# A change to a kernel

A Trainium2 kernel in Tile. Each change is traced through the code before it is run; then its result is given, and at the end why.

## The inputs

From the reference program:

~~~python
D_MODEL = 1024
BATCH = 1
SEQ = 256
DEPTH = 2
DEC_BATCH = 8
DEC_SEQ = 8
PAST_LEN = 2048
PAGE_SIZE = 128
N_META = 16
GLA_HEADS = 4
GLA_DK = D_MODEL // 2 // GLA_HEADS
GLA_DV = D_MODEL // GLA_HEADS
GLA_KEY = GLA_HEADS * GLA_DK
GLA_VAL = GLA_HEADS * GLA_DV
GATE_RANK = 16
GATE_TAU = 16.0
CHUNK = 64
CONV_CH = D_MODEL
CONV_WIDTH = 31
D_FF = 2816
EPS = 1e-6
SPLITS = (GLA_KEY, GLA_KEY, GLA_VAL, GLA_VAL, GATE_RANK, 2 * CONV_CH, D_MODEL, D_MODEL)
D_IN = GLA_KEY * 2 + GLA_VAL * 2 + GATE_RANK + 2 * CONV_CH + 2 * D_MODEL
kernel_name = "gla_conformer_conv_macaron_decode_step"
_first_inputs = setup_inputs
_narrow_inputs = setup_inputs
~~~

The reference program's inputs, by name, type and shape:

~~~text
x_prompt: float32 [1, 256, 1024]
x_sample: float32 [8, 8, 1024]
state_gla: float32 [2, 8, 4, 128, 256]
cache_conv: float32 [2, 8, 30, 1024]
meta_tokens: float32 [16, 1024]
norm_ffn1: float32 [2, 1024]
w_ffn1_gate: float32 [2, 1024, 2816]
w_ffn1_up: float32 [2, 1024, 2816]
w_ffn1_down: float32 [2, 2816, 1024]
norm_mix: float32 [2, 1024]
w_in: float32 [2, 1024, 7184]
w_decay_up: float32 [2, 16, 512]
b_decay: float32 [2, 512]
gla_norm: float32 [2, 1024]
w_dw: float32 [2, 31, 1024]
b_dw: float32 [2, 1024]
conv_norm: float32 [2, 1024]
w_pw: float32 [2, 1024, 1024]
w_out: float32 [2, 1024, 1024]
norm_ffn2: float32 [2, 1024]
w_ffn2_gate: float32 [2, 1024, 2816]
w_ffn2_up: float32 [2, 1024, 2816]
w_ffn2_down: float32 [2, 2816, 1024]
norm_final: float32 [1024]
~~~

## The kernel

This version passes the check below.

~~~python
from contextlib import ExitStack
import numpy as np
import concourse.bass as bass
import concourse.tile as tile
from concourse import mybir
from concourse._compat import with_exitstack
F32 = mybir.dt.float32
F32R = mybir.dt.float32r
U32 = mybir.dt.uint32
AF = mybir.ActivationFunctionType
ALU = mybir.AluOpType
D = 1024
KB = D // 128
DEPTH = 2
META = 16
SEQ = 256
NS = 8
LS = 8
NSAMP = NS * LS
T = SEQ + NSAMP + META
TY = SEQ + NSAMP
TP = 384
PROMPT = META + SEQ
FF = 2816
FB = FF // 128
HEADS = 4
DK = 128
DV = 256
RANK = 16
TAPS = 31
HIST = TAPS - 1
EPS = 1e-6
TAU = 16.0
UP = HIST + PROMPT
US = HIST + LS
UW = UP + NS * US
CHUNK = 128
HALF = CHUNK // 2
NCH = SEQ // CHUNK
O_Q, O_K, O_V, O_G, O_LR = 0, 512, 1024, 2048, 3072
O_A = O_LR + RANK
O_GA = O_A + D
O_MA = O_GA + D
O_MB = O_MA + D
V_F1, V_MIX, V_GLA, V_CN, V_F2, V_BDW = 0, 16, 32, 48, 64, 80
V_FIN = 96
V_DW = 104
NV = V_DW + DEPTH * KB * TAPS
C_ID = 0
C_SEQ = 128
C_CUM = C_SEQ + NS
TAIL = NSAMP + META
N_CUM = 2 * CHUNK + 2 * TAIL
NC_CONST = C_CUM + N_CUM
V_WIDTH = (352, 344, 344)
V_OFF = (0, 336, 680)
def weight_plan():
    plan = []
    for l in range(DEPTH):
        plan += [("gu", l, 1, i) for i in range(2 * FB)]
        plan += [("dn", l, 1, i) for i in range(4 * KB)]
        plan += [("glu", l, 0, i) for i in range(6)]
        plan += [("v", l, O_V, i) for i in range(12)]
        plan += [("glu", l, 0, i) for i in range(6, 2 * KB)]
        plan += [("in", l, O_Q, i) for i in range(4)]
        plan += [("in", l, O_K, i) for i in range(4)]
        plan += [("in", l, O_G, i) for i in range(8)]
        plan += [("in", l, O_MA, i) for i in range(8)]
        plan += [("in", l, O_MB, i) for i in range(8)]
        plan += [("pw", l, 0, i) for i in range(8)]
        plan += [("out", l, 0, i) for i in range(8)]
        plan += [("gu", l, 2, i) for i in range(2 * FB)]
        plan += [("dn", l, 2, i) for i in range(4 * KB)]
    return plan
DN_CUT = (0, 6, 11, 17, 22)
def piece_shape(kind, i):
    if kind == "dn":
        return DN_CUT[i % 4 + 1] - DN_CUT[i % 4], 128
    if kind == "v":
        return KB // 4, V_WIDTH[i // 4]
    return KB, 128
class Clocked:
    def __init__(self, eng, add):
        self.eng = eng
        self.add = add
    def __getattr__(self, name):
        fn = getattr(self.eng, name)
        def call(*args, **kw):
            out = kw["out"] if "out" in kw else args[0]
            n = 1
            for x in out.shape[1:]:
                n *= x
            self.add(n * {"reciprocal": 6.25}.get(name, 1.04) + 110.0)
            return fn(*args, **kw)
        return call
@with_exitstack
def trunk_kernel(ctx, tc, wts, x_in, vecs, consts, masks, wdecay, cache, state,
                 y_out, sp_out, ss_out, u_out):
    nc = tc.nc
    PE, ACT, POOL, SP = nc.tensor, nc.scalar, nc.gpsimd, nc.sync
    clock = {"pe": 0.0, "dve": 0.0}
    def dve_time(t):
        clock["dve"] += t
    DVE = Clocked(nc.vector, dve_time)
    def mm(out, a, b, start, stop):
        n = 1
        for x in b.shape[1:]:
            n *= x
        clock["pe"] += (n / 2.4 + 2.5) * (4 if b.dtype == F32 else 1)
        PE.matmul(out, a, b, start=start, stop=stop)
    cst = ctx.enter_context(tc.tile_pool(name="cst", bufs=1))
    wpool = ctx.enter_context(tc.tile_pool(name="wts", bufs=2))
    tmp = ctx.enter_context(tc.tile_pool(name="tmp", bufs=2))
    psum = ctx.enter_context(tc.tile_pool(name="psum", bufs=4, space=bass.MemoryType.PSUM))
    h = cst.tile([128, KB, T], F32, name="h")
    xh = cst.tile([128, KB, TP], F32R, name="xh")
    xl = cst.tile([128, KB, TP], F32R, name="xl")
    u = cst.tile([128, KB, UW], F32, name="u")
    vec = cst.tile([128, NV], F32, name="vec")
    con = cst.tile([128, NC_CONST], F32, name="con")
    msk = cst.tile([128, 3 * 128], U32, name="msk")
    ones_d = cst.tile([128, 128], F32, name="ones_d")
    ones_v = cst.tile([128, 128], F32, name="ones_v")
    eps = cst.tile([128, 1], F32, name="eps")
    one = cst.tile([128, 1], F32, name="one")
    scratch = cst.tile([128, 1], F32, name="scratch")
    probs = [cst.tile([128, 3, 128], F32, name=f"probs{i}") for i in range(2)]
    ident = con[:, C_ID:C_ID + 128]
    seqm = con[:, C_SEQ:C_SEQ + NS]
    def vcol(base, l, b, n=KB):
        return vec[:, base + l * n + b:base + l * n + b + 1]
    def bank(name, tag="mm", bufs=4):
        return psum.tile([128, 512], F32, tag=tag, name=name, bufs=bufs)
    def row(name, bufs=2, dt=F32):
        return tmp.tile([128, T], dt, tag=name, name=name, bufs=bufs)
    def grp(g):
        return slice(g * 128, (g + 1) * 128)
    class Weights:
        RAW = 4
        SPLIT = 5
        LEAD = 3
        def __init__(self):
            self.plan = weight_plan()
            self.raw = {}
            self.hl = {}
            self.loaded = 0
            self.split_to = 0
            self.at = -1
            self.off = [0]
            for kind, _, _, i in self.plan:
                nk, nw = piece_shape(kind, i)
                self.off.append(self.off[-1] + 128 * nk * nw)
        def load(self, upto):
            while self.loaded <= min(upto, len(self.plan) - 1):
                i = self.loaded
                nk, nw = piece_shape(self.plan[i][0], self.plan[i][3])
                t = wpool.tile([128, 1024], F32, tag="raw", name=f"raw{i}", bufs=self.RAW)
                SP.dma_start(t[:, :nk * nw], wts[self.off[i]:self.off[i + 1]].rearrange("(p c) -> p c", p=128))
                self.raw[i] = t
                self.loaded += 1
        def split(self, upto):
            while self.split_to <= min(upto, len(self.plan) - 1):
                i = self.split_to
                kind = self.plan[i][0]
                nk, nw = piece_shape(kind, self.plan[i][3])
                self.load(i)
                raw = self.raw.pop(i)[:, :nk * nw]
                wh = wpool.tile([128, 1024], F32R, tag="wh", name=f"wh{i}", bufs=self.SPLIT)
                wl = wpool.tile([128, 1024], F32R, tag="wl", name=f"wl{i}", bufs=self.SPLIT)
                ACT.copy(wh[:, :nk * nw], raw)
                eng = DVE if kind in ("gu", "dn", "out") else POOL
                eng.tensor_tensor(out=wl[:, :nk * nw], in0=raw, in1=wh[:, :nk * nw].bitcast(F32), op=ALU.subtract)
                self.hl[i] = [t[:, :nk * nw].rearrange("p (k c) -> p k c", k=nk) for t in (wh, wl)]
                self.split_to += 1
        def use(self, kind):
            self.at += 1
            i = self.at
            assert self.plan[i][0] == kind, (self.plan[i], kind)
            self.split(i + self.LEAD)
            self.load(self.split_to + self.RAW - 1)
            return self.hl.pop(i)
    W = Weights()
    tasks = []
    filler = [None]
    def fill():
        if filler[0] is not None and clock["dve"] + 7000.0 < clock["pe"]:
            if next(filler[0], 0) == 0:
                filler[0] = None
    def tick():
        task = tasks.pop(0) if tasks else None
        if task is not None:
            task()
        fill()
    def mm3(out, w, a, k, start, stop, n, wk=None):
        wk = k if wk is None else wk
        wh, wl = w[0][:, wk], w[1][:, wk]
        ah, al = a[0][:, k, 0:n], a[1][:, k, 0:n]
        mm(out[:, 0:n], wh, ah, start, False)
        mm(out[:, 0:n], wh, al, False, False)
        mm(out[:, 0:n], wl, ah, False, stop)
    X = (xh, xl)
    def proj(out, w, a, n=T):
        for k in range(KB):
            mm3(out, w, a, k, k == 0, k == KB - 1, n)
            tick()
    def proj_pair(o0, o1, w0, w1, a, n=T, ready=KB - 1):
        for o, w in ((o0, w0), (o1, w1)):
            for k in range(ready):
                mm3(o, w, a, k, k == 0, False, n)
        for k in range(ready, KB):
            for o, w in ((o0, w0), (o1, w1)):
                mm3(o, w, a, k, False, k == KB - 1, n)
    class Norm:
        def __init__(self):
            self.sum = None
            self.last = None
        def add(self, src, n=T, eng=POOL):
            if self.sum is None:
                self.sum = tmp.tile([128, TP], F32, tag="ssum", name="ssum", bufs=2)
                POOL.memset(self.sum[:, n:TP], 0.0)
                ACT.activation(self.sum[:, 0:n], src, AF.Square)
            else:
                sq = row("sq", bufs=2)
                ACT.activation(sq[:, 0:n], src, AF.Square)
                eng.tensor_tensor(out=self.sum[:, 0:n], in0=self.sum[:, 0:n], in1=sq[:, 0:n], op=ALU.add)
        def rstd(self, ones, n=T):
            return self.inverse(self.mean_sqrt(ones, n), n)
        def add_last(self, src, n=T):
            self.last = row("sq", bufs=2)
            ACT.activation(self.last[:, 0:n], src, AF.Square)
        def mean_sqrt(self, ones, n=T):
            ps = bank("nrm", "aux", 2)
            mm(ps[:, 0:n], ones, self.sum[:, 0:n], True, self.last is None)
            if self.last is not None:
                mm(ps[:, 0:n], ones, self.last[:, 0:n], False, True)
            sd = row("sd", bufs=1)
            ACT.activation(sd[:, 0:n], ps[:, 0:n], AF.Sqrt, bias=eps)
            return sd
        def inverse(self, sd, n=T):
            r = row("rstd", bufs=2)
            DVE.reciprocal(r[:, 0:n], sd[:, 0:n])
            return r
    def emit_x(b, gcol, norm, n=T, add=True):
        src = h[:, b, 0:n]
        ACT.activation(xh[:, b, 0:n], src, AF.Identity, scale=gcol)
        DVE.scalar_tensor_tensor(out=xl[:, b, 0:n], in0=src, scalar=gcol, in1=xh[:, b, 0:n].bitcast(F32),
                                 op0=ALU.mult, op1=ALU.subtract)
        if add:
            norm.add(src, n)
    def ffn(norm, next_block, n=T, ready=KB - 1, aside=None):
        rstd = None
        with tc.tile_pool(name="ffn", bufs=1, reuse_waits="tile") as fp:
            ah = fp.tile([128, FB, T], F32R, name="act_hi")
            al = fp.tile([128, FB, T], F32R, name="act_lo")
            for j in range(FB):
                pg = bank("pg", *(("mm", 4), ("cv", 1))[j % 3 == 2])
                pu = bank("pu", *(("mm", 4), ("cs", 1))[j % 3 == 2])
                w0 = W.use("gu")
                if j == 8 and aside is not None:
                    aside()
                if j == 0:
                    w1 = W.use("gu")
                    proj_pair(pg, pu, w0, w1, X, n, ready)
                    rstd = norm.rstd(ones_d, n)
                else:
                    proj(pg, w0, X, n)
                DVE.tensor_tensor(out=pg[:, 0:n], in0=pg[:, 0:n], in1=rstd[:, 0:n], op=ALU.mult)
                s = row("gate", bufs=2)
                ACT.activation(s[:, 0:n], pg[:, 0:n], AF.Silu)
                if j:
                    w1 = W.use("gu")
                    proj(pu, w1, X, n)
                DVE.tensor_tensor(out=pu[:, 0:n], in0=pu[:, 0:n], in1=rstd[:, 0:n], op=ALU.mult)
                DVE.tensor_tensor(out=pu[:, 0:n], in0=pu[:, 0:n], in1=s[:, 0:n], op=ALU.mult)
                ACT.copy(ah[:, j, 0:n], pu[:, 0:n])
                DVE.tensor_tensor(out=al[:, j, 0:n], in0=pu[:, 0:n], in1=ah[:, j, 0:n].bitcast(F32),
                                  op=ALU.subtract)
            ACT.activation(scratch, eps, AF.Sqrt)
            for m in range(KB):
                pd = bank("pd")
                for q in range(4):
                    w = W.use("dn")
                    for k in range(DN_CUT[q], DN_CUT[q + 1]):
                        mm3(pd, w, (ah, al), k, k == 0, k == FB - 1, n, k - DN_CUT[q])
                DVE.scalar_tensor_tensor(out=h[:, m, 0:n], in0=pd[:, 0:n], scalar=0.5, in1=h[:, m, 0:n],
                                         op0=ALU.mult, op1=ALU.add)
                next_block(m)
    def u_sample(b):
        return u[:, b, UP:UW].rearrange("p (s w) -> p s w", s=NS)
    def mixer(l, norm, next_block):
        last = l == DEPTH - 1
        n = TY if last else T
        skip = META if last else 0
        clock["pe"] = clock["dve"] = 0.0
        mx, gl, kx = ExitStack(), ExitStack(), ExitStack()
        mp = mx.enter_context(tc.tile_pool(name="mix", bufs=1, reuse_waits="tile"))
        gp = gl.enter_context(tc.tile_pool(name="gla", bufs=1, reuse_waits="tile"))
        kp = kx.enter_context(tc.tile_pool(name="key", bufs=1, reuse_waits="tile"))
        lah = mp.tile([128, 3, 512], F32R, tag="wg", name="lah")
        lal = mp.tile([128, 3, 512], F32R, tag="sb", name="lal")
        qt = gp.tile([128, HEADS, T], F32, name="qt")
        kt = gp.tile([128, HEADS, TP], F32, name="kt")
        kuT = gp.tile([128, 4, HEADS * DK], F32, name="kuT")
        v = gp.tile([128, 3, HEADS * DV], F32, name="v")
        dec = gp.tile([128, HEADS, 2 * NCH + NS], F32, name="dec")
        rT = gp.tile([128, 3], F32, name="rT")
        alr = kp.tile([128, TP], F32R, name="alr")
        wds = kp.tile([128, 512], F32R, name="wds")
        wdec = kp.tile([128, 512], F32, tag="la", name="wdec", bufs=3)
        wdr = kp.tile([128, 512], F32R, tag="la", name="wdr", bufs=3)
        lr = kp.tile([128, 3, RANK], F32, name="lr")
        la = {}
        cum = kp.tile([128, N_CUM], F32R, name="cum")
        lrs = kp.tile([128, 3, 128], F32, name="lrs")
        ku = kp.tile([128, HEADS, TP], F32, name="ku")
        ACT.dma_start(wdec, wdecay[l])
        for t in (kt, ku):
            POOL.memset(t[:, :, T:TP], 0.0)
        POOL.memset(lrs, 0.0)
        for c in (RANK, 64 + RANK):
            POOL.memset(lrs[:, :, c:c + 1], 1.0)
        ACT.copy(cum, con[:, C_CUM:])
        ACT.copy(wds[0:64], wdec[0:64])
        ACT.copy(wdr[64:128], wdec[64:128])
        POOL.tensor_tensor(out=wds[64:128], in0=wdec[64:128], in1=wdr[64:128].bitcast(F32), op=ALU.subtract)
        POOL.memset(kuT[0:64, 3], 0.0)
        cnorm = Norm()
        ready = [0]
        def conv_gen():
            for b in range(KB):
                while b >= ready[0]:
                    yield 1
                acc = bank("acc", "cv", 1)
                acs = bank("acs", "cs", 1)
                us = u_sample(b)
                accs = acs[:, 0:NSAMP].rearrange("p (s w) -> p s w", s=NS)
                for i in range(TAPS):
                    wcol = vec[:, V_DW + (l * KB + b) * TAPS + i:V_DW + (l * KB + b) * TAPS + i + 1]
                    for o, src in ((acc[:, skip:PROMPT], u[:, b, skip + i:PROMPT + i]), (accs, us[:, :, i:i + LS])):
                        if i == 0:
                            DVE.tensor_scalar(out=o, in0=src, scalar1=wcol, scalar2=vcol(V_BDW, l, b),
                                              op0=ALU.mult, op1=ALU.add)
                        else:
                            DVE.scalar_tensor_tensor(out=o, in0=src, scalar=wcol, in1=o, op0=ALU.mult, op1=ALU.add)
                    if i == TAPS - 1:
                        ACT.copy(u[:, b, 0:SEQ], acc[:, META:PROMPT])
                        ACT.copy(u[:, b, SEQ:TY], acs[:, 0:NSAMP])
                        if not last:
                            ACT.copy(u[:, b, TY:T], acc[:, 0:META])
                        cnorm.add(u[:, b, 0:n], n)
                    yield 1
        conv = conv_gen()
        def decay_lr():
            for c in (0, 64):
                ACT.copy(lrs[:, :, c:c + RANK].bitcast(F32R), lr)
            POOL.tensor_tensor(out=lrs[:, :, 32:32 + RANK], in0=lr, in1=lrs[:, :, 0:RANK], op=ALU.subtract)
        def decay_alr():
            pt = bank("plr", "aux", 2)
            for g in range(3):
                PE.transpose(pt[:, grp(g)], lrs[:, g], ident)
                clock["pe"] += 108.0
            ACT.copy(alr, pt[:, :TP])
        pz = {}
        def decay_z(g):
            pz[g] = bank("pz", *(("aux", 2) if g < 2 else ("mm", 4)))
            mm(pz[g], alr[:, grp(g)], wds, True, True)
            la[g] = kp.tile([128, 512], F32, tag="la", name="la", bufs=3)
            ACT.activation(la[g], pz[g], AF.Abs)
        def decay_exp():
            for g in range(3):
                ACT.activation(la[g], la[g], AF.Exp, scale=-1.0)
        def decay_ln():
            for g in range(3):
                ACT.activation(la[g], la[g], AF.Ln, bias=one)
        def decay_min(g):
            DVE.scalar_tensor_tensor(out=la[g], in0=pz[g], scalar=0.0, in1=la[g], op0=ALU.min, op1=ALU.subtract)
        def decay_split(g):
            ACT.copy(lah[:, g], la[g])
            POOL.tensor_tensor(out=lal[:, g], in0=la[g], in1=lah[:, g].bitcast(F32), op=ALU.subtract)
        def cumulate(out, hd, g):
            hs = slice(hd * DK, (hd + 1) * DK)
            m = cum[:, 0:2 * CHUNK] if g < NCH else cum[:, 2 * CHUNK:N_CUM]
            mm(out, lah[:, g, hs], m, True, False)
            mm(out, lal[:, g, hs], m, False, True)
        def decay_prompt(hd):
            pb = bank("pb", "aux", 2)
            for g in range(NCH):
                cumulate(pb[:, 2 * g * CHUNK:2 * (g + 1) * CHUNK], hd, g)
            v4 = pb.rearrange("p (g x c) -> p g x c", g=NCH, x=2)
            for dst, x, sign in ((qt, 0, 1.0), (kt, 0, -1.0), (ku, 1, 1.0)):
                ACT.activation(dst[:, hd, 0:SEQ].rearrange("p (g c) -> p g c", g=NCH), v4[:, :, x], AF.Exp,
                               scale=sign / TAU)
            ACT.activation(dec[:, hd, 0:2 * NCH], pb[:, CHUNK - 1::CHUNK], AF.Exp, scale=1.0 / TAU)
        def decay_tail(h0):
            pb = bank("pbt", "aux", 2)
            for e in range(2):
                cumulate(pb[:, 2 * e * TAIL:2 * (e + 1) * TAIL], h0 + e, NCH)
            v4 = pb[:, 0:4 * TAIL].rearrange("p (h x c) -> p h x c", h=2, x=2)
            hh = slice(h0, h0 + 2)
            for dst, x, sign in ((qt, 0, 1.0), (kt, 0, -1.0), (ku, 1, 1.0)):
                ACT.activation(dst[:, hh, SEQ:T], v4[:, :, x], AF.Exp, scale=sign / TAU)
            ACT.activation(dec[:, hh, 2 * NCH:], v4[:, :, 0, LS - 1:NSAMP:LS], AF.Exp, scale=1.0 / TAU)
        def decay_end():
            POOL.memset(ku[:, :, CHUNK - 1:SEQ:CHUNK], 1.0)
        def v_proj(i):
            nw = V_WIDTH[i]
            pv = [bank("pv") for _ in range(3)]
            for c in range(4):
                wh, wl = W.use("v")
                for g in range(3):
                    for k in range(2):
                        kk = 2 * c + k
                        mm(pv[g][:, :nw], xh[:, kk, grp(g)], wh[:, k], kk == 0, False)
                        mm(pv[g][:, :nw], xl[:, kk, grp(g)], wh[:, k], False, False)
                        mm(pv[g][:, :nw], xh[:, kk, grp(g)], wl[:, k], False, kk == KB - 1)
                        tick()
            nv = nw - (RANK if i == 0 else 0)
            if i == 0:
                for g in range(3):
                    ACT.activation(lr[:, g], pv[g][:, nv:nw], AF.Identity, scale=rT[:, g:g + 1])
            for g in range(3):
                ACT.activation(v[:, g, V_OFF[i]:V_OFF[i] + nv], pv[g][:, :nv], AF.Identity, scale=rT[:, g:g + 1])
        shared = {}
        def glu_block(j):
            pa, pg = bank("pa"), bank("pga")
            w0 = W.use("glu")
            if j == 0:
                w1 = W.use("glu")
                proj_pair(pg, pa, w0, w1, X)
                shared["rstd"] = norm.rstd(ones_d)
                pt = bank("rT", "aux", 2)
                for g in range(3):
                    mm(pt[:, g:g + 1], norm.sum[:, grp(g)], ones_d[:, 0:1], True, True)
                sT = tmp.tile([128, 3], F32, tag="sT", name="sT", bufs=1)
                ACT.activation(sT, pt[:, 0:3], AF.Sqrt, bias=eps)
                DVE.reciprocal(rT, sT)
            else:
                proj(pg, w0, X)
            DVE.tensor_tensor(out=pg[:, :T], in0=pg[:, :T], in1=shared["rstd"], op=ALU.mult)
            s = row("gate", bufs=2)
            ACT.activation(s, pg[:, :T], AF.Sigmoid)
            if j:
                w1 = W.use("glu")
                proj(pa, w1, X)
            DVE.tensor_tensor(out=pa[:, :T], in0=pa[:, :T], in1=shared["rstd"], op=ALU.mult)
            DVE.tensor_tensor(out=u[:, j, HIST:HIST + META], in0=pa[:, TY:T], in1=s[:, TY:T], op=ALU.mult)
            DVE.tensor_tensor(out=u[:, j, HIST + META:UP], in0=pa[:, :SEQ], in1=s[:, :SEQ], op=ALU.mult)
            DVE.tensor_tensor(
                out=u_sample(j)[:, :, HIST:US],
                in0=pa[:, SEQ:TY].rearrange("p (s w) -> p s w", s=NS),
                in1=s[:, SEQ:TY].rearrange("p (s w) -> p s w", s=NS), op=ALU.mult)
            SP.dma_start(u_out[l, j], u[:, j])
            ready[0] = j + 1
            if j == 0:
                filler[0] = conv
        for j in range(3):
            glu_block(j)
        rstd = shared["rstd"]
        v_proj(0)
        at = {0: decay_lr, 6: decay_alr, 14: decay_exp, 18: decay_ln, 70: decay_end}
        for g in range(3):
            at.update({10 + g: lambda g=g: decay_z(g), 24 + g: lambda g=g: decay_min(g),
                       32 + 2 * g: lambda g=g: decay_split(g)})
        for hd in range(HEADS):
            at[48 + 3 * hd] = lambda hd=hd: decay_prompt(hd)
        at.update({60: lambda: decay_tail(0), 64: lambda: decay_tail(2)})
        tasks.extend([at.get(k) for k in range(71)])
        v_proj(1)
        v_proj(2)
        for j in range(3, KB):
            glu_block(j)
        assert not tasks
        for hd in range(HEADS):
            pq = bank("pq")
            proj(pq, W.use("in"), X, n)
            DVE.scalar_tensor_tensor(out=pq[:, 0:n], in0=pq[:, 0:n], scalar=DK ** -0.5, in1=rstd[:, 0:n],
                                     op0=ALU.mult, op1=ALU.mult)
            DVE.tensor_tensor(out=qt[:, hd, 0:n], in0=pq[:, 0:n], in1=qt[:, hd, 0:n], op=ALU.mult)
        def transposes(hd):
            pt = bank("ptr", "aux", 2)
            for g in range(3):
                PE.transpose(pt[:, grp(g)], ku[:, hd, grp(g)], ident)
                clock["pe"] += 108.0
            hs = slice(hd * DK, (hd + 1) * DK)
            ACT.copy(kuT[:, 0:3, hs], pt[:, :384].rearrange("p (g d) -> p g d", g=3))
            ACT.copy(kuT[64:128, 3, hs], pt[64:128, grp(2)])
        for hd in range(HEADS):
            pk = bank("pk")
            proj(pk, W.use("in"), X)
            DVE.tensor_tensor(out=pk[:, :T], in0=pk[:, :T], in1=rstd, op=ALU.mult)
            DVE.tensor_tensor(out=kt[:, hd, :T], in0=pk[:, :T], in1=kt[:, hd, :T], op=ALU.mult)
            DVE.tensor_tensor(out=ku[:, hd, :T], in0=pk[:, :T], in1=ku[:, hd, :T], op=ALU.mult)
            tasks.extend([None] * (7 if hd else 17) + [lambda hd=hd: transposes(hd)])
        def gate_block(b, fn, dst):
            pg = bank("pgate")
            proj(pg, W.use("in"), X, n)
            DVE.tensor_tensor(out=pg[:, 0:n], in0=pg[:, 0:n], in1=rstd[:, 0:n], op=ALU.mult)
            if dst is not None:
                ACT.activation(dst[:, b, 0:n], pg[:, 0:n], fn)
            else:
                s = row("gate", bufs=2)
                ACT.activation(s[:, 0:n], pg[:, 0:n], fn)
                POOL.tensor_tensor(out=wg[:, b, 0:n], in0=wg[:, b, 0:n], in1=s[:, 0:n], op=ALU.mult)
        wg = mp.tile([128, KB, T], F32, tag="wg", name="wg")
        sb = mp.tile([128, KB, T], F32, tag="sb", name="sb")
        gate_block(0, AF.Silu, wg)
        gate_block(1, AF.Silu, wg)
        gate_block(2, AF.Silu, wg)
        while tasks:
            tick()
        kx.close()
        hp = gl.enter_context(tc.tile_pool(name="heads", bufs=1, reuse_waits="tile"))
        s0 = {}
        def load_s0(i):
            if i < 2 * HEADS:
                t = hp.tile([128, NS // 2, DV], F32, tag="s0", name="s0", bufs=3)
                SP.dma_start(t, state[l, i // 2, i % 2])
                s0[i] = t
        for i in range(3):
            load_s0(i)
        def scores(hd, st):
            ps = bank("sc")
            for g in range(3):
                e = min((g + 1) * 128, n)
                mm(ps[:, g * 128:e], kt[:, hd, grp(g)], qt[:, hd, g * 128:e], True, True)
            DVE.copy_predicated(probs[hd % 2].rearrange("p g c -> p (g c)")[:, :n], msk[:, :n], ps[:, :n])
        def prompt_state(hd, st, part):
            ks = slice(hd * DK, (hd + 1) * DK)
            vs = slice(hd * DV, (hd + 1) * DV)
            pu = bank("upd", "aux", 2)
            if part == 0:
                sp = st["sp"] = hp.tile([128, 2 * NCH, DV], F32, tag="sp", name="sp", bufs=1)
                mm(pu[:, 0:DV], kuT[:, 3, ks], v[:, 2, vs], True, True)
                ACT.activation(sp[:, 0], pu[:, 0:DV], AF.Identity, scale=dec[:, hd, 1:2])
                return
            sp = st["sp"]
            for g in range(NCH):
                mm(pu[:, g * DV:(g + 1) * DV], kuT[:, g, ks], v[:, g, vs], True, True)
            for g in range(NCH):
                if g:
                    ACT.activation(sp[:, 2 * g], sp[:, 2 * g - 1], AF.Identity, scale=dec[:, hd, 2 * g + 1:2 * g + 2])
                DVE.scalar_tensor_tensor(out=sp[:, 2 * g + 1], in0=sp[:, 2 * g], scalar=dec[:, hd, 2 * g:2 * g + 1],
                                         in1=pu[:, g * DV:(g + 1) * DV], op0=ALU.mult, op1=ALU.add)
            SP.dma_start(sp_out[l, hd], sp[:, 2 * NCH - 1])
        def prompt_out(hd, st, vb):
            sp = st["sp"]
            pr = probs[hd % 2]
            o = st["o", vb] = bank("o")
            vs = slice(hd * DV + vb * 128, hd * DV + (vb + 1) * 128)
            ss = slice(vb * 128, (vb + 1) * 128)
            for g in range(NCH):
                mm(o[:, grp(g)], v[:, g, vs], pr[:, g], True, False)
                mm(o[:, grp(g)], sp[:, 2 * g, ss], qt[:, hd, grp(g)], False, True)
            mm(o[:, SEQ:n], v[:, 2, vs], pr[:, 2, 0:n - SEQ], True, False)
        def mask_ku(hd, st):
            km = st["km"] = hp.tile([64, NS, DK], F32, tag="km", name="km", bufs=1)
            src = kuT[0:64, 2, hd * DK:(hd + 1) * DK]
            POOL.tensor_tensor(out=km, in0=src.unsqueeze(1).to_broadcast([64, NS, DK]),
                               in1=seqm[0:64].unsqueeze(2).to_broadcast([64, NS, DK]), op=ALU.mult)
        def sample_out(hd, st, half, vb):
            t = s0[2 * hd + half]
            for i in range(NS // 2):
                s = half * (NS // 2) + i
                cs = slice(SEQ + s * LS, SEQ + (s + 1) * LS)
                mm(st["o", vb][:, cs], t[:, i, vb * 128:(vb + 1) * 128], qt[:, hd, cs], False, s == NS - 1)
        def sample_state(hd, st, p):
            km = st["km"]
            pus = [bank("upds", "aux", 2) for _ in range(2)]
            for e in range(2):
                for half in range(2):
                    s = half * (NS // 2) + 2 * p + e
                    r = slice(32 * half, 32 * half + 32)
                    mm(pus[half][:, e * DV:(e + 1) * DV], km[r, s], v[r, 2, hd * DV:(hd + 1) * DV], True, True)
            for half in range(2):
                t = s0[2 * hd + half]
                for e in range(2):
                    i = 2 * p + e
                    s = half * (NS // 2) + i
                    DVE.scalar_tensor_tensor(out=t[:, i], in0=t[:, i], scalar=dec[:, hd, 2 * NCH + s:2 * NCH + s + 1],
                                             in1=pus[half][:, e * DV:(e + 1) * DV], op0=ALU.mult, op1=ALU.add)
            if p == 1:
                for half in range(2):
                    SP.dma_start(ss_out[l, hd, half], s0.pop(2 * hd + half))
                    load_s0(2 * hd + half + 3)
        def head_evict(hd, st):
            ot = st["ot"] = hp.tile([128, 2, T], F32, tag="ot", name="ot", bufs=1)
            st["n"] = Norm()
            for vb in range(2):
                ACT.copy(ot[:, vb, 0:n], st["o", vb][:, 0:n])
                st["n"].add(ot[:, vb, 0:n], n)
        def head_norm_a(hd, st):
            st["sd"] = st["n"].mean_sqrt(ones_v, n)
        def head_norm_b(hd, st):
            r = st["n"].inverse(st["sd"], n)
            ot = st["ot"]
            for vb in range(2):
                b = 2 * hd + vb
                DVE.scalar_tensor_tensor(out=ot[:, vb, 0:n], in0=ot[:, vb, 0:n], scalar=vcol(V_GLA, l, b),
                                         in1=r[:, 0:n], op0=ALU.mult, op1=ALU.mult)
                POOL.tensor_tensor(out=wg[:, b, 0:n], in0=wg[:, b, 0:n], in1=ot[:, vb, 0:n], op=ALU.mult)
        hs = [{} for _ in range(HEADS)]
        def head_start(hd):
            st = hs[hd]
            return {0: lambda: (scores(hd, st), mask_ku(hd, st)), 1: lambda: prompt_state(hd, st, 0),
                    2: lambda: prompt_state(hd, st, 1)}
        def head_tasks(hd):
            st = hs[hd]
            at = {
                0: lambda: prompt_out(hd, st, 0),
                3: lambda: prompt_out(hd, st, 1),
                7: lambda: sample_out(hd, st, 0, 0),
                9: lambda: sample_out(hd, st, 0, 1),
                11: lambda: sample_out(hd, st, 1, 0),
                13: lambda: (sample_out(hd, st, 1, 1), head_evict(hd, st)),
                15: lambda: sample_state(hd, st, 0),
                18: lambda: sample_state(hd, st, 1),
            }
            if hd:
                at[5] = lambda: head_norm_a(hd - 1, hs[hd - 1])
                at[10] = lambda: head_norm_b(hd - 1, hs[hd - 1])
            if hd + 1 < HEADS:
                at.update({21 + k: f for k, f in head_start(hd + 1).items()})
            else:
                at[23] = lambda: head_norm_a(hd, st)
                at[28] = lambda: head_norm_b(hd, st)
            return [at.get(k) for k in range(29)]
        at = head_start(0)
        tasks.extend([at.get(k) for k in range(9)])
        for hd in range(HEADS):
            tasks.extend(head_tasks(hd))
        for b in range(3, KB):
            gate_block(b, AF.Silu, wg)
        for b in range(KB):
            gate_block(b, AF.Sigmoid, None)
        cn = {}
        def conv_norm_a():
            cn["sd"] = cnorm.mean_sqrt(ones_d, n)
        def conv_norm_b():
            cn["r"] = cnorm.inverse(cn["sd"], n)
        def conv_scale(b):
            cb = u[:, b, 0:n]
            DVE.scalar_tensor_tensor(out=cb, in0=cb, scalar=vcol(V_CN, l, b), in1=cn["r"][:, 0:n],
                                     op0=ALU.mult, op1=ALU.mult)
        def conv_act():
            for b in range(KB):
                ACT.activation(u[:, b, 0:n], u[:, b, 0:n], AF.Silu)
        def conv_split(b):
            cb = u[:, b, 0:n]
            ACT.copy(cn["ch"][:, b, 0:n], cb)
            DVE.tensor_tensor(out=cn["cl"][:, b, 0:n], in0=cb, in1=cn["ch"][:, b, 0:n].bitcast(F32), op=ALU.subtract)
        for b in range(KB):
            if b == 2:
                while next(conv, 0):
                    pass
                filler[0] = None
                while tasks:
                    tick()
                gl.close()
                lp = mx.enter_context(tc.tile_pool(name="late", bufs=1, reuse_waits="tile"))
                cn["ch"] = lp.tile([128, KB, T], F32R, name="ch")
                cn["cl"] = lp.tile([128, KB, T], F32R, name="cl")
                mh = lp.tile([128, KB, T], F32R, name="mh")
                ml = lp.tile([128, KB, T], F32R, name="ml")
                tasks.extend([None] * 7 + [conv_norm_a, None, None, None, conv_norm_b, None, None])
                for c in range(KB):
                    tasks.extend([lambda c=c: conv_scale(c), None])
                tasks.append(conv_act)
                for c in range(KB):
                    tasks.append(lambda c=c: conv_split(c))
            gate_block(b, AF.Sigmoid, sb)
        while tasks:
            tick()
        C = (cn["ch"], cn["cl"])
        def merge(b, pp):
            DVE.tensor_tensor(out=pp[:, 0:n], in0=pp[:, 0:n], in1=sb[:, b, 0:n], op=ALU.mult)
            DVE.tensor_tensor(out=pp[:, 0:n], in0=pp[:, 0:n], in1=wg[:, b, 0:n], op=ALU.add)
            ACT.copy(mh[:, b, 0:n], pp[:, 0:n])
            DVE.tensor_tensor(out=ml[:, b, 0:n], in0=pp[:, 0:n], in1=mh[:, b, 0:n].bitcast(F32),
                              op=ALU.subtract)
        p0, p1 = bank("pw"), bank("pw")
        w0, w1 = W.use("pw"), W.use("pw")
        proj_pair(p0, p1, w0, w1, C, n)
        merge(0, p0)
        merge(1, p1)
        for b in range(2, KB):
            pp = bank("pw")
            proj(pp, W.use("pw"), C, n)
            merge(b, pp)
        def residual(b, po):
            DVE.tensor_tensor(out=h[:, b, 0:n], in0=po[:, 0:n], in1=h[:, b, 0:n], op=ALU.add)
            next_block(b)
        M = (mh, ml)
        p0, p1 = bank("po"), bank("po")
        w0, w1 = W.use("out"), W.use("out")
        proj_pair(p0, p1, w0, w1, M, n)
        residual(0, p0)
        residual(1, p1)
        for b in range(2, KB):
            po = bank("po")
            proj(po, W.use("out"), M, n)
            residual(b, po)
        mx.close()
    with tc.manual_schedule():
        SP.dma_start(vec[:, :V_DW], vecs[:, :V_DW])
        SP.dma_start(h[:, 0:2], x_in[:, 0:2])
        W.load(1)
        SP.dma_start(h[:, 2:5], x_in[:, 2:5])
        SP.dma_start(h[:, 5:KB], x_in[:, 5:KB])
        W.load(W.RAW - 1)
        DVE.memset(eps, EPS)
        DVE.memset(ones_d, 1.0 / D)
        DVE.memset(ones_v, 1.0 / DV)
        ACT.activation(scratch, eps, AF.Square)
        DVE.memset(one, 1.0)
        for p in probs:
            DVE.memset(p, 0.0)
        def block_to(base, l, n=T):
            nm = Norm()
            return nm, (lambda b: emit_x(b, vcol(base, l, b), nm, n))
        def side_loads(l):
            ACT.dma_start(u, cache[l])
            if l == 0:
                SP.dma_start(con, consts)
                SP.dma_start(msk, masks)
                SP.dma_start(vec[:, V_DW:], vecs[:, V_DW:])
                zero = tmp.tile([128, KB], F32, tag="zero", name="zero", bufs=1)
                DVE.memset(zero, 0.0)
                for t in (xh, xl):
                    ACT.copy(t[:, :, T:TP], zero.unsqueeze(2).to_broadcast([128, KB, TP - T]))
        norm = Norm()
        for b in range(KB):
            emit_x(b, vcol(V_F1, 0, b), norm, add=False)
            if b == 1:
                W.split(1)
        W.split(2)
        for b in range(KB):
            norm.add(h[:, b], eng=DVE)
        for l in range(DEPTH):
            n = TY if l == DEPTH - 1 else T
            nxt, to = block_to(V_MIX, l)
            ffn(norm, to, ready=KB - 1 if l else 2, aside=lambda: side_loads(l))
            norm = nxt
            nxt, to = block_to(V_F2, l, n)
            mixer(l, norm, to)
            norm = nxt
            if l + 1 < DEPTH:
                nxt, to = block_to(V_F1, l + 1)
            else:
                nxt = Norm()
                to = lambda b, nm=nxt: (nm.add if b < KB - 1 else nm.add_last)(h[:, b, 0:TY], TY)
            ffn(norm, to, n)
            norm = nxt
        r = norm.rstd(ones_d, TY)
        for b in range(KB):
            DVE.scalar_tensor_tensor(out=h[:, b, 0:TY], in0=h[:, b, 0:TY], scalar=vec[:, V_FIN + b:V_FIN + b + 1],
                                     in1=r[:, 0:TY], op0=ALU.mult, op1=ALU.mult)
            SP.dma_start(y_out[:, b], h[:, b, 0:TY])
def kernel(**inputs):
    import concourse.bacc as bacc
    from concourse.bass_utils import run_bass_kernel_spmd
    a = {k: np.asarray(v) for k, v in inputs.items()}
    f32 = np.float32
    def blocks(w):
        k, n = w.shape
        return w.reshape(k // 128, 128, n).transpose(1, 0, 2)
    win = [blocks(a["w_in"][l]) for l in range(DEPTH)]
    sq = {("pw", l): blocks(a["w_pw"][l]) for l in range(DEPTH)}
    sq.update({("out", l): blocks(a["w_out"][l]) for l in range(DEPTH)})
    ffw = {(l, f, x): blocks(a[f"w_ffn{f}_{x}"][l])
           for l in range(DEPTH) for f in (1, 2) for x in ("gate", "up", "down")}
    flat = []
    for kind, l, off, i in weight_plan():
        nk, nw = piece_shape(kind, i)
        if kind == "gu":
            src = ffw[l, off, ("gate", "up")[i % 2]][:, :, i // 2 * 128:(i // 2 + 1) * 128]
        elif kind == "dn":
            m, c = divmod(i, 4)
            src = ffw[l, off, "down"][:, DN_CUT[c]:DN_CUT[c + 1], m * 128:(m + 1) * 128]
        elif kind == "glu":
            o = (O_GA, O_A)[i % 2] + i // 2 * 128
            src = win[l][:, :, o:o + 128]
        elif kind == "v":
            m, c = divmod(i, 4)
            ks = slice(c * nk, (c + 1) * nk)
            src = win[l][:, ks, off + V_OFF[m]:off + (V_OFF + (HEADS * DV,))[m + 1]]
            if m == 0:
                src = np.concatenate([src, win[l][:, ks, O_LR:O_LR + RANK]], axis=2)
        elif kind == "in":
            src = win[l][:, :, off + i * nw:off + (i + 1) * nw]
        else:
            src = sq[kind, l][:, :, i * nw:(i + 1) * nw]
        assert src.shape == (128, nk, nw)
        flat.append(src.reshape(-1))
    wts = np.concatenate(flat)
    tok = np.concatenate([a["x_prompt"][0], a["x_sample"].reshape(NSAMP, D), a["meta_tokens"]], axis=0)
    x_in = np.ascontiguousarray(tok.T.reshape(KB, 128, T).transpose(1, 0, 2))
    def cols(v):
        return v.reshape(-1, 128).T
    vecs = np.empty((128, NV), f32)
    for base, name in ((V_F1, "norm_ffn1"), (V_MIX, "norm_mix"), (V_GLA, "gla_norm"), (V_CN, "conv_norm"),
                       (V_F2, "norm_ffn2"), (V_BDW, "b_dw")):
        vecs[:, base:base + 16] = cols(a[name])
    vecs[:, V_FIN:V_FIN + 8] = cols(a["norm_final"])
    vecs[:, V_DW:] = a["w_dw"].reshape(DEPTH, TAPS, KB, 128).transpose(3, 0, 2, 1).reshape(128, -1)
    consts = np.zeros((128, NC_CONST), f32)
    consts[:, C_ID:C_ID + 128] = np.eye(128, dtype=f32)
    pos = np.arange(CHUNK)
    src_pos, dst_pos = pos[:, None], pos[None, :]
    cumw = consts[:, C_CUM:]
    cumw[:, 0:CHUNK] = (np.where((src_pos >= HALF) & (src_pos <= dst_pos), 1, 0)
                        - np.where((src_pos < HALF) & (src_pos > dst_pos), 1, 0))
    cumw[:, CHUNK:2 * CHUNK] = src_pos > dst_pos
    cumw[:, 2 * CHUNK - 1] = pos < HALF
    for lo, c in [(i * LS, LS) for i in range(NS)] + [(NSAMP, META)]:
        r = slice(lo, lo + c)
        cumw[r, 2 * CHUNK + lo:2 * CHUNK + lo + c] = src_pos[:c] <= dst_pos[:, :c]
        cumw[r, 2 * CHUNK + TAIL + lo:2 * CHUNK + TAIL + lo + c] = src_pos[:c] > dst_pos[:, :c]
    for s in range(NS):
        consts[s * LS:(s + 1) * LS, C_SEQ + s] = 1
    tri = np.triu(np.ones((CHUNK, CHUNK), np.uint32))
    masks = np.zeros((128, 3, 128), np.uint32)
    for g in range(NCH):
        masks[:, g] = tri
    masks[64:64 + META, 2, 64:64 + META] = tri[:META, :META]
    for s in range(NS):
        r = slice(s * LS, (s + 1) * LS)
        masks[r, 2, r] = tri[:LS, :LS]
    wdec = np.zeros((DEPTH, 128, HEADS * DK), f32)
    for c in (0, 32, 64):
        wdec[:, c:c + RANK] = a["w_decay_up"]
    for c in (0, 64):
        wdec[:, c + RANK] = a["b_decay"]
    cache = np.zeros((DEPTH, 128, KB, UW), f32)
    cc = a["cache_conv"].reshape(DEPTH, NS, HIST, KB, 128).transpose(0, 4, 3, 1, 2)
    cache[:, :, :, UP:].reshape(DEPTH, 128, KB, NS, US)[...] = 0
    cview = cache[:, :, :, UP:].reshape(DEPTH, 128, KB, NS, US).copy()
    cview[..., :HIST] = cc
    cache[:, :, :, UP:] = cview.reshape(DEPTH, 128, KB, NS * US)
    state = np.ascontiguousarray(
        a["state_gla"].reshape(DEPTH, 2, NS // 2, HEADS, DK, DV).transpose(0, 3, 1, 4, 2, 5))
    feeds = {
        "wts": wts, "x_in": x_in, "vecs": vecs,
        "consts": consts, "masks": masks.reshape(128, 384), "wdecay": wdec, "cache": cache, "state": state,
    }
    outs = {
        "y": (128, KB, TY), "sp": (DEPTH, HEADS, DK, DV),
        "ss": (DEPTH, HEADS, 2, DK, NS // 2, DV), "u": (DEPTH, KB, 128, UW),
    }
    nc = bacc.Bacc("TRN2", target_bir_lowering=False, num_devices=1)
    args = [nc.dram_tensor(f"in_{k}", v.shape, mybir.dt.from_np(v.dtype), kind="ExternalInput").ap()
            for k, v in feeds.items()]
    args += [nc.dram_tensor(f"out_{k}", s, F32, kind="ExternalOutput").ap() for k, s in outs.items()]
    with tile.TileContext(nc) as tc:
        trunk_kernel(tc, *args)
    res = run_bass_kernel_spmd(nc, [{f"in_{k}": v for k, v in feeds.items()}], core_ids=[0]).results[0]
    y = np.asarray(res["out_y"]).transpose(2, 1, 0).reshape(TY, D)
    ub = np.asarray(res["out_u"])
    up = ub[:, :, :, UP - HIST:UP].transpose(0, 3, 1, 2).reshape(DEPTH, 1, HIST, D)
    us = ub[:, :, :, UP:].reshape(DEPTH, KB, 128, NS, US)[..., US - HIST:]
    us = us.transpose(0, 3, 4, 1, 2).reshape(DEPTH, NS, HIST, D)
    sp = np.asarray(res["out_sp"]).reshape(DEPTH, 1, HEADS, DK, DV)
    ss = np.asarray(res["out_ss"]).transpose(0, 2, 4, 1, 3, 5).reshape(DEPTH, NS, HEADS, DK, DV)
    c = np.ascontiguousarray
    return (c(y[:SEQ].reshape(1, SEQ, D)), c(y[SEQ:].reshape(NS, LS, D)), c(sp), c(up), c(ss), c(us))
~~~

## The check

Each version is built for the chip and then run in the instruction-level simulator with its race detector on. The run must end, and the outputs must be finite and agree with the reference within bounds. A version can fail by a data race, a semaphore race, a deadlock, NaN or inf, wrong values, a read of memory that it has not written, or a refusal by the build. The simulator fills memory that was never written with NaN and refuses most reads of bytes that still belong to an earlier tile. Tile gives a tile its slot at its first write; tiles of one tag take their slots in the order in which the code first writes them, while other ready work may be reordered; a deadlock over slots is found when the kernel is built.

## Change 1, to the kernel above

~~~diff
--- before.py
+++ after.py
@@ -51,7 +51,8 @@
 C_CUM = C_SEQ + NS
 TAIL = NSAMP + META
 N_CUM = 2 * CHUNK + 2 * TAIL
-NC_CONST = C_CUM + N_CUM
+C_PLACE = C_CUM + N_CUM
+NC_CONST = C_PLACE + NSAMP
 V_WIDTH = (352, 344, 344)
 V_OFF = (0, 336, 680)
 def weight_plan():
@@ -127,6 +128,7 @@
     probs = [cst.tile([128, 3, 128], F32, name=f"probs{i}") for i in range(2)]
     ident = con[:, C_ID:C_ID + 128]
     seqm = con[:, C_SEQ:C_SEQ + NS]
+    place = con[:, C_PLACE:C_PLACE + NSAMP]
     def vcol(base, l, b, n=KB):
         return vec[:, base + l * n + b:base + l * n + b + 1]
     def bank(name, tag="mm", bufs=4):
@@ -300,7 +302,7 @@
         lal = mp.tile([128, 3, 512], F32R, tag="sb", name="lal")
         qt = gp.tile([128, HEADS, T], F32, name="qt")
         kt = gp.tile([128, HEADS, TP], F32, name="kt")
-        kuT = gp.tile([128, 4, HEADS * DK], F32, name="kuT")
+        kuT = gp.tile([128, 3, HEADS * DK], F32, name="kuT")
         v = gp.tile([128, 3, HEADS * DV], F32, name="v")
         dec = gp.tile([128, HEADS, 2 * NCH + NS], F32, name="dec")
         rT = gp.tile([128, 3], F32, name="rT")
@@ -319,11 +321,10 @@
         POOL.memset(lrs, 0.0)
         for c in (RANK, 64 + RANK):
             POOL.memset(lrs[:, :, c:c + 1], 1.0)
-        ACT.copy(cum, con[:, C_CUM:])
+        ACT.copy(cum, con[:, C_CUM:C_CUM + N_CUM])
         ACT.copy(wds[0:64], wdec[0:64])
         ACT.copy(wdr[64:128], wdec[64:128])
         POOL.tensor_tensor(out=wds[64:128], in0=wdec[64:128], in1=wdr[64:128].bitcast(F32), op=ALU.subtract)
-        POOL.memset(kuT[0:64, 3], 0.0)
         cnorm = Norm()
         ready = [0]
         def conv_gen():
@@ -482,8 +483,7 @@
                 PE.transpose(pt[:, grp(g)], ku[:, hd, grp(g)], ident)
                 clock["pe"] += 108.0
             hs = slice(hd * DK, (hd + 1) * DK)
-            ACT.copy(kuT[:, 0:3, hs], pt[:, :384].rearrange("p (g d) -> p g d", g=3))
-            ACT.copy(kuT[64:128, 3, hs], pt[64:128, grp(2)])
+            ACT.copy(kuT[:, :, hs], pt[:, :384].rearrange("p (g d) -> p g d", g=3))
         for hd in range(HEADS):
             pk = bank("pk")
             proj(pk, W.use("in"), X)
@@ -516,6 +516,9 @@
                 t = hp.tile([128, NS // 2, DV], F32, tag="s0", name="s0", bufs=3)
                 SP.dma_start(t, state[l, i // 2, i % 2])
                 s0[i] = t
+        qz = [hp.tile([128, 2 * (128 + LS)], F32, name=f"qz{i}") for i in range(2)]
+        for t in qz:
+            POOL.memset(t, 0.0)
         for i in range(3):
             load_s0(i)
         def scores(hd, st):
@@ -530,7 +533,7 @@
             pu = bank("upd", "aux", 2)
             if part == 0:
                 sp = st["sp"] = hp.tile([128, 2 * NCH, DV], F32, tag="sp", name="sp", bufs=1)
-                mm(pu[:, 0:DV], kuT[:, 3, ks], v[:, 2, vs], True, True)
+                mm(pu[:, 0:DV], kuT[NSAMP:NSAMP + 32, 2, ks], v[NSAMP:NSAMP + 32, 2, vs], True, True)
                 ACT.activation(sp[:, 0], pu[:, 0:DV], AF.Identity, scale=dec[:, hd, 1:2])
                 return
             sp = st["sp"]
@@ -557,12 +560,22 @@
             src = kuT[0:64, 2, hd * DK:(hd + 1) * DK]
             POOL.tensor_tensor(out=km, in0=src.unsqueeze(1).to_broadcast([64, NS, DK]),
                                in1=seqm[0:64].unsqueeze(2).to_broadcast([64, NS, DK]), op=ALU.mult)
-        def sample_out(hd, st, half, vb):
-            t = s0[2 * hd + half]
-            for i in range(NS // 2):
-                s = half * (NS // 2) + i
-                cs = slice(SEQ + s * LS, SEQ + (s + 1) * LS)
-                mm(st["o", vb][:, cs], t[:, i, vb * 128:(vb + 1) * 128], qt[:, hd, cs], False, s == NS - 1)
+        def spread_q(hd):
+            v4 = qz[hd % 2].rearrange("p (h x) -> p h x", h=2)[:, :, 0:128].rearrange("p h (j c) -> p h j c", c=32)
+            POOL.tensor_copy(out=v4[:, :, :, 0:LS],
+                             in_=qt[:, hd, SEQ:TY].rearrange("p (h j t) -> p h j t", h=2, t=LS))
+        def sample_out(hd, st):
+            po = bank("pso", "aux", 2)
+            for half in range(2):
+                for j in range(NS // 2):
+                    c = 32 * (half * (NS // 2) + j)
+                    mm(po[32 * j:32 * j + 32, 0:DV], qz[hd % 2][:, c:c + 32], s0[2 * hd + half][:, j],
+                       half == 0, half == 1)
+            os = st["os"] = hp.tile([128, 2, T], F32, tag="ot", name="os", bufs=1).rearrange("p a t -> p (a t)")
+            ACT.copy(os[:, 0:DV], po[:, 0:DV])
+        def sample_place(hd, st):
+            for vb in range(2):
+                mm(st["o", vb][:, SEQ:TY], st["os"][:, vb * 128:(vb + 1) * 128], place, False, True)
         def sample_state(hd, st, p):
             km = st["km"]
             pus = [bank("upds", "aux", 2) for _ in range(2)]
@@ -601,23 +614,21 @@
         hs = [{} for _ in range(HEADS)]
         def head_start(hd):
             st = hs[hd]
-            return {0: lambda: (scores(hd, st), mask_ku(hd, st)), 1: lambda: prompt_state(hd, st, 0),
+            return {0: lambda: (scores(hd, st), spread_q(hd), mask_ku(hd, st)), 1: lambda: prompt_state(hd, st, 0),
                     2: lambda: prompt_state(hd, st, 1)}
         def head_tasks(hd):
             st = hs[hd]
             at = {
                 0: lambda: prompt_out(hd, st, 0),
                 3: lambda: prompt_out(hd, st, 1),
-                7: lambda: sample_out(hd, st, 0, 0),
-                9: lambda: sample_out(hd, st, 0, 1),
-                11: lambda: sample_out(hd, st, 1, 0),
-                13: lambda: (sample_out(hd, st, 1, 1), head_evict(hd, st)),
+                9: lambda: sample_out(hd, st),
+                13: lambda: (sample_place(hd, st), head_evict(hd, st)),
                 15: lambda: sample_state(hd, st, 0),
                 18: lambda: sample_state(hd, st, 1),
             }
             if hd:
-                at[5] = lambda: head_norm_a(hd - 1, hs[hd - 1])
-                at[10] = lambda: head_norm_b(hd - 1, hs[hd - 1])
+                at[2] = lambda: head_norm_a(hd - 1, hs[hd - 1])
+                at[5] = lambda: head_norm_b(hd - 1, hs[hd - 1])
             if hd + 1 < HEADS:
                 at.update({21 + k: f for k, f in head_start(hd + 1).items()})
             else:
@@ -806,7 +817,7 @@
     consts[:, C_ID:C_ID + 128] = np.eye(128, dtype=f32)
     pos = np.arange(CHUNK)
     src_pos, dst_pos = pos[:, None], pos[None, :]
-    cumw = consts[:, C_CUM:]
+    cumw = consts[:, C_CUM:C_CUM + N_CUM]
     cumw[:, 0:CHUNK] = (np.where((src_pos >= HALF) & (src_pos <= dst_pos), 1, 0)
                         - np.where((src_pos < HALF) & (src_pos > dst_pos), 1, 0))
     cumw[:, CHUNK:2 * CHUNK] = src_pos > dst_pos
@@ -817,6 +828,10 @@
         cumw[r, 2 * CHUNK + TAIL + lo:2 * CHUNK + TAIL + lo + c] = src_pos[:c] > dst_pos[:, :c]
     for s in range(NS):
         consts[s * LS:(s + 1) * LS, C_SEQ + s] = 1
+    for s in range(NS):
+        for t in range(LS):
+            half, j = divmod(s, NS // 2)
+            consts[32 * j + LS * half + t, C_PLACE + s * LS + t] = 1
     tri = np.triu(np.ones((CHUNK, CHUNK), np.uint32))
     masks = np.zeros((128, 3, 128), np.uint32)
     for g in range(NCH):
~~~

### Trace

1. The hunks in diff order.
- `C_PLACE`, `NC_CONST`: `con` and `consts` grow from 552 to 616 columns.
- `place`: a new view `con[:, 552:616]`.
- `kuT` goes from 4 to 3 planes. Its plane-3 memset goes, and so does the second copy in `transposes`.
- `cum` now copies a bounded slice.
- `qz`: two tiles `[128, 272]` in pool "heads", memset by POOL.
- `prompt_state` part 0 contracts 32 rows from partition 64 instead of 128 rows.
- `sample_out` is rewritten. `spread_q` and `sample_place` are new. `os` takes tag "ot", and `pso` takes PSUM tag "aux".
- The task table changes: sample tasks at 9 and 13, `head_norm_a`/`head_norm_b` at 2 and 5.
- Host: `cumw` is bounded and the one-hot columns are added.

2. Constants. `C_CUM` = 128+8 = 136 and `N_CUM` = 256+160 = 416, so `C_PLACE` = 552. The copy into `cum` is 416 wide on both sides. `cumw` is a view of the same 416 columns, so its writes still land in `consts`. `SP.dma_start(con, consts)` fills all 616 columns in layer 0, before any mixer. `place` is therefore written before its first read.

3. Does dropping plane 3 lose anything? The old product used rows 64..127 of group 2 with zeros below. The new one uses `kuT[64:96, 2, ks]` and `v[64:96, 2, vs]`. Rows 64..79 are the 16 meta tokens. Rows 80..95 are tokens 336..351, which `POOL.memset(t[:, :, T:TP], 0.0)` set to zero in `ku`, and `transposes` carries those zeros into `kuT`. The matching `v` rows come from zero columns of `xh` and `xl`, scaled by a finite `rT` (1/sqrt(eps)), so they are finite. Dropped rows 96..127 contributed zero. The sum is unchanged. Both operands start at partition 64, a permitted row tile. The output goes to its own "aux" tile, so no other row tile shares that bank while the tile is live.

4. `spread_q` layout. `(h x)` with h=2 gives x=136. The first 128 of each half split into j=4 of 32. Writes land at 136h + 32j + t, t=0..7. The input `qt[:, hd, 256:320]` splits as h=2, j=4, t=8, so s = 4h+j. Shapes are [128,2,4,8] on both sides. POOL reads and writes SBUF only.

5. The window read by `sample_out` is c = 32(4·half + j), 32 wide.
- half 0, j=0: columns 0..31, data at offsets 0..7.
- half 0, j=3: columns 96..127, data at 96..103.
- half 1, j=0: columns 128..159, data at 136..143, so offsets 8..15.
- half 1, j=3: columns 224..255, data at 232..239, offsets 8..15.

Could one half's data leak into the other's offsets? Columns 128..135 are the unused tail of half 0, and 160..167 are x = 24..31 of half 1. Both are left at the memset zero. The spread always rewrites the same 64 columns, so the zeros survive reuse of `qz[hd % 2]`. No leak.

6. PSUM of `pso`. For half 0 the four matmuls start groups at partitions 0, 32, 64 and 96 of one bank, and half 1 adds to each. Does the start for j=1 clear the bits of j=0? The Trainium skill's PSUM page states that a first matmul clears the bank only in the quadrants it writes, and that groups in different quadrants of one bank are independent. Each output is exactly one quadrant, so the j=0 bits stay set. Different column tiles may write one bank, and all eight use the full 128 rows, so no row-tile conflict arises. The Trainium skill's TensorE page allows starts 0/32/64/96 for the output. All 128 partitions × 256 columns are written before `ACT.copy(os[:, 0:DV], po[:, 0:DV])`.

7. Value of the placement. Row 32j + 8·half + t of `os` holds q of sample s, step t against `s0`. The host puts the 1 at that row, column 8s+t, with `half, j = divmod(s, 4)`. For s=5, t=2: half=1, j=1, row 42; by step 5, j=1 offset 8+2 is row 42. The last row is 96+15 = 111. `os` is the stationary operand, `[128,128]` per vb, and the output is `[128 dv, 64]`, which matches `o[:, 256:320]`. Rows 16..31 of each quadrant are zero and finite, so no NaN enters through the one-hot product.

8. Accumulation into `o`. The last start in `prompt_out` is `mm(o[:, SEQ:n], ..., True, False)`. It clears the bank's bits and sets those of 256..n. `sample_place` at 13 follows with start False over 256..319, so it adds. No other matmul touches that bank between 3 and 13. This holds for n=336 and n=320.

9. Slot "ot" with bufs=1 now serves `os` and `ot`. Order for head 1: `ot` of head 0 was written at 13 of head 0; its last readers are in `head_norm_b` at task 5 of head 1. `os` is first written at 9 and last read at 13 by both `sample_place` matmuls; then `head_evict` writes the new `ot`. Had `head_norm_b` stayed at 10, `os` would wait on a later reader; the move to 5 removes that cycle. For head 3, `head_norm_b` sits at 28, with no later `os` in that pool. Only columns 0..255 of `os` are read, all written.

10. The moved `head_norm_a` at 2 allocates `sd` (bufs=1), consumed at 5. `conv_norm_a` is queued only after the head tasks drain. "aux" has two slots; `pso`, `nrm` and `upd` are each emptied by an instruction issued in the same task, so no allocation waits on a later one. `ssum` holds `cnorm` plus one head's sum; the head sum is finished at 2, before the next at 13.

11. `qz` reuse. `spread_q(hd+1)` at 21 writes the other buffer, last read by `sample_out(hd-1)` earlier. The memsets land in memory of the closed "key" pool, whose last users were issued before `kx.close()`. `s0` is read at 9 and updated from 15, an order Tile tracks.

12. Space in bytes at the "heads" peak.
- cst: 10752+12288+12288+19392+2400+2464+1536+1024+96+3072 = 65312.
- wts: 16384+20480+20480 = 57344.
- tmp: 3072+2688+1344+2688+2688+64 = 12544.
- mix: 21504.
- gla: 5376+6144+6144+12288+192+32 = 30176.
- heads: 12288+4096+4096+2688+2176 = 25344.

The total is 212224. The Trainium skill's SBUF page gives about 208 KiB usable, about 212,800, leaving about 600 bytes. The former total was 211840. It fits, tightly.

13. Weighing. Layout, placement, PSUM bits and slot order all close. The riskiest new access is the four-quadrant accumulation in `pso`, closed by `po[32 * j:32 * j + 32, 0:DV]`, one quadrant per group. What remains is the margin of about 600 bytes and the column tile at partition 96. The forecast is that the version passes.

Verdict before the run: it passes the check (chance of passing: 82 in 100).

### Result

The version passed the check. It also gave the right result on a Trainium2 chip.

## Why change 1 passed

A near version deadlocked:

~~~text
DeadlockException: Deadlock detected!
Tile os_4663 (needed by I-4664, InstTensorCopy from kernel.py::575) is waiting for a slot of tag 'ot' of pool 'heads' (bufs=1); all of that tag's slots are held by ot_4429.
Tile raw128_4691 (needed by I-4692, InstDMACopy from kernel.py::160) is waiting for a slot of tag 'raw' of pool 'wts' (bufs=4); all of that tag's slots are held by raw124_4402, raw125_4470, raw126_4557, raw127_4619.
Tile acc_4739 (needed by I-4741, InstTensorScalarPtr from kernel.py::95) is waiting for a slot of tag 'cv' of pool 'psum' (bufs=1); all of that tag's slots are held by acc_4449.
[cut]
~~~

From that version to this one:

~~~diff
--- before.py
+++ after.py
@@ -622,12 +622,12 @@
                 0: lambda: prompt_out(hd, st, 0),
                 3: lambda: prompt_out(hd, st, 1),
-                6: lambda: sample_out(hd, st),
-                11: lambda: (sample_place(hd, st), head_evict(hd, st)),
+                9: lambda: sample_out(hd, st),
+                13: lambda: (sample_place(hd, st), head_evict(hd, st)),
                 15: lambda: sample_state(hd, st, 0),
                 18: lambda: sample_state(hd, st, 1),
             }
             if hd:
-                at[5] = lambda: head_norm_a(hd - 1, hs[hd - 1])
-                at[10] = lambda: head_norm_b(hd - 1, hs[hd - 1])
+                at[2] = lambda: head_norm_a(hd - 1, hs[hd - 1])
+                at[5] = lambda: head_norm_b(hd - 1, hs[hd - 1])
             if hd + 1 < HEADS:
                 at.update({21 + k: f for k, f in head_start(hd + 1).items()})
~~~

The place most likely to break was tag `ot`, with `bufs=1`, which now serves both `os` and `ot`. A later tile of that tag cannot start until the earlier tile's last reader has run.

Head hd-1's `ot` is last read by the POOL multiply in `head_norm_b`. In the passing version `at[5] = lambda: head_norm_b(hd - 1, hs[hd - 1])` precedes `9: lambda: sample_out(hd, st)`, whose ACT copy first writes `os`. At 13, `sample_place` issues the last reads of `os` before `head_evict` takes the slot. In the kernel before the change, the next `ot` was written at 13, after the norm at 10.

The near version ran `sample_out` at 6 and `head_norm_b` at 10. Its message says `os_4663` waits while `ot_4429` holds the slot. The waiting copy stands on ACT; the likely circle is that the gate's Sigmoid and the weight copies behind it on ACT stall the POOL gate product and weight subtract that need them, and these stand ahead of the norm's POOL multiply. The `raw` and `cv` waits listed fit this, though the part printed does not give the whole circle. The rule comes from the code's order and the message. That deadlock was found in the build, so nothing of it reached a chip; the passing version was right on one.

The trace in hindsight. The forecast was right. Step 9 decided it: it named the shared `ot` slot and the move of `head_norm_b` to 5, and foresaw that "`os` would wait on a later reader" with the norm at 10. It left the likely circle through ACT and POOL untraced. The sums of step 12 recount to 212224 bytes, with about 600 left of about 212,800, and 211840 before. Step 11's "land in memory of the closed "key" pool" rests on a guess about placement. The pass and the chip run settle the two doubts of step 13: the space margin and the column tile at partition 96.

To carry over. When a new tile joins a one-slot tag, check in issue order that the previous holder's last reader comes before the new tile's first write, and move that reader earlier if later work on the same engines would otherwise be caught behind the wait.
